# Residual layer mixing an RWKV-style recurrence with sparse and sliding-window attention

A Trainium2 kernel in Tile, and a series of changes to it. Each change is traced through the code, then its result is given.

The kernel normalises and transposes 1024 tokens of width 1024, keeps them as a rounded part `x_hi` and a remainder `x_lo`, and forms each projection from three matmuls per K tile, in `mm3` or, for `wa` and `k0`, in `begun`. `rwkv` makes two passes of 128 channels (two heads of 64) over 16 chunks of 64 tokens, with most working tiles drawn from nine shared `t4` slots and the state carried from chunk to chunk through `psN`. `attention` computes compressed, selected and windowed branches, and `finish` gates, merges and projects them and adds the residual. A `Stream` called `fill` holds projection generators and issues their matmuls in time budgets between the steps of the other phases. Semaphores derived from the order in which the code accesses each tile order the engines and the DMA queues.

## The inputs

The reference program's inputs, by name, type and shape:

~~~text
x: float32 [1, 1024, 1024]
norm_g: float32 [1, 1024]
w_in: float32 [1, 1024, 6808]
b_merge: float32 [1, 3, 1024]
cmp_pe_k: float32 [1, 32, 64]
cmp_w1_k: float32 [1, 2048, 128]
cmp_w2_k: float32 [1, 128, 64]
cmp_pe_v: float32 [1, 32, 64]
cmp_w1_v: float32 [1, 2048, 128]
cmp_w2_v: float32 [1, 128, 64]
swa_sinks: float32 [1, 4]
rwkv_mu: float32 [1, 896]
rwkv_w0: float32 [1, 256]
rwkv_w2: float32 [1, 64, 256]
rwkv_a0: float32 [1, 256]
rwkv_a2: float32 [1, 64, 256]
rwkv_k_k: float32 [1, 256]
rwkv_k_a: float32 [1, 256]
rwkv_r_k: float32 [1, 4, 64]
rwkv_ln_w: float32 [1, 256]
rwkv_ln_b: float32 [1, 256]
rwkv_v0: float32 [0, 256]
rwkv_v1: float32 [0, 256, 32]
rwkv_v2: float32 [0, 32, 256]
proj_a: float32 [1, 512, 1024]
proj_b: float32 [1, 256, 1024]
proj_c: float32 [1, 256, 1024]
w_out: float32 [1, 1024, 1024]
final_g: float32 [1024]
~~~

## The kernel

This version passes the check below. Parts that the changes do not touch are left out, as marked.

~~~python
import math
from contextlib import ExitStack
import concourse.bass as bass
import concourse.tile as tile
from concourse import mybir
from concourse._compat import with_exitstack
from concourse.masks import make_identity
F32 = mybir.dt.float32
F32R = mybir.dt.float32r
BF16 = mybir.dt.bfloat16
AF = mybir.ActivationFunctionType
OP = mybir.AluOpType
AX = mybir.AxisListType
PSUM = bass.MemoryType.PSUM
P = 128
T = 1024
D = 1024
KT = D // P
NH = 512
NB = T // P
CH = 64
NCH = T // CH
HB = CH // 2
G_LORA = (2400, 2400)
G_KK = (1000, 1500)
G_GM = (1390, 840)
G_BK = (600, 600)
G_UV = (190, 280)
G_INV = (15000, 16500)
G_P1 = (1680, 2800)
G_CH = (640, 1040)
G_GN = (2500, 3250)
G_V, G_CM = 13000, 2880
G_Q, G_SCORE, G_OWN, G_FIRST, G_LAST = (1510, 90, 1110), (500, 950, 950), 390, (780, 1390, 1330), (480, 1140, 700)
TB, LATE = 6, 4
CP = 1
WR, WB = 512, 2
G_0, WP, PSP = 0, 1, 0
START = "x:0 wa:0-2 x:1 wa:2-8 k0:0-2 x:2 k0:2-8 x:3 z6 x:4 x:5 x:6 x:7"
SE = 0
RQ = 512
ORDER = (0, 1, 2, 3, 4, 5, 6, 7)
PB, NMB, LAG = 6, 4, 6
NEG = -1e30
LINE = 64
NORM_EPS = 1e-6
GN_EPS = 64e-5
DEC = math.exp(-0.5)
OFF = dict(a_q=0, kv_cmp=512, kv_slc=768, kv_win=1024, gate=1280, a_z=1304, b_q=1816,
           b_kv=2072, b_z=2328, c_shift=2584, c_z=3480, merge=3736)
W_TILES, W_COLS = {}, []
def _tile(name, *ranges):
    W_TILES[name] = len(W_COLS)
    W_COLS.append(ranges)
# ... lines 55 to 76 left out
V_COLS = [(OFF["kv_slc"] + 128, 64), (OFF["kv_win"] + 128, 64),
          (OFF["kv_slc"] + 192, 64), (OFF["kv_win"] + 192, 64),
          (OFF["b_kv"] + 128, 128), (OFF["gate"], 24)]
NV = sum(n for _, n in V_COLS)
VSET = {("slc", 0): 0, ("win", 0): 1, ("slc", 1): 2, ("win", 1): 3, ("b", 0): 4, ("b", 1): 5}
VEC = dict(norm_g=0, b_merge=8, mu_wa=32, mu_r=33, mu_k=35, mu_v=37, w0=39, a0=41, k_k=43,
           k_a=45, r_k=47, ln_w=49, ln_b=51)
NVEC = 53
class Stream:
    def __init__(self):
        self.tasks = []
        self.open = False
        self.due = 0.0
    def add(self, *gens):
        self.tasks += gens
    def run(self, ns):
        self.due += ns
        while self.due > 0 and self.tasks:
            self.open = True
            try:
                self.due -= next(self.tasks[0])
            except StopIteration:
                self.tasks.pop(0)
                self.open = False
    def first(self, *gens):
        i = int(self.open)
        self.tasks[i:i] = gens
    def need(self, *gens):
        while any(g in self.tasks for g in gens):
            dense(self.tasks.pop(0))
            self.open = False
    def finish(self):
        if self.open:
            dense(self.tasks.pop(0))
            self.open = False
    def drain(self):
        self.run(1e12)
def dense(gen):
    for _ in gen:
        pass
def lined(pool, cols, **kw):
    n = LINE // 4
    return pool.tile([P, (cols + n - 1) // n * n], F32, **kw)[:, 0:cols]
@with_exitstack
def trunk(ctx, tc, a, out):
    nc = tc.nc
    pe, act, dve, pool = nc.tensor, nc.scalar, nc.vector, nc.gpsimd
    cst = ctx.enter_context(tc.tile_pool(name="cst", bufs=1))
    edge = ctx.enter_context(tc.tile_pool(name="edge", bufs=1, side="right"))
    rowok = edge.tile([P, 8], F32, name="rowok")[:, 0:1]
    xh_stack = ctx.enter_context(ExitStack())
    xhp = xh_stack.enter_context(tc.tile_pool(name="xh", bufs=1, side="right"))
    wst = ctx.enter_context(tc.tile_pool(name="wst", bufs=2))
    pj_stack = ctx.enter_context(ExitStack())
    gst = pj_stack.enter_context(tc.tile_pool(name="gst", bufs=2))
    pj = pj_stack.enter_context(tc.tile_pool(name="pj", bufs=2, space=PSUM))
# ... lines 133 to 137 left out
    def col(name, i=0, t=vec):
        return t[:, VEC[name] + i:VEC[name] + i + 1]
    def split_w(src, n):
        hi, lo = wst.tile([P, n], F32R, name="wh"), wst.tile([P, n], F32R, name="wl")
        if not isinstance(src, list):
            src = [src[:, i:i + WR] for i in range(0, n, WR)]
        c1 = 0
        for piece in src:
            c = slice(c1, c1 + piece.shape[-1])
            c1 = c.stop
            load_w(wst.tile([P, WR], F32, name="wr", bufs=WB)[:, 0:piece.shape[-1]], piece, hi[:, c], lo[:, c])
        return hi, lo
    def load_w(raw, src, hi, lo):
        nc.sync.dma_start(raw, src)
        act.activation(hi, raw, AF.Copy)
        weng[0].tensor_sub(lo, raw, hi.bitcast(F32))
    weng = [dve]
    x_hi = xhp.tile([P, KT, T], F32R, name="x_hi")
    x_lo = xhp.tile([P, KT, T], F32R, name="x_lo")
    ident = cst.tile([P, P], F32, name="ident")
    make_identity(nc, ident)
    def mm3(ps, lhs, rhs, n):
        cost = max(107.0, ps.shape[-1] / 2.4)
        for k in range(n):
            lh, ll = lhs(k)
            rh, rl = rhs(k)
            pe.matmul(ps, lh, rh, start=k == 0, stop=False)
            yield cost
            pe.matmul(ps, lh, rl, start=False, stop=False)
            yield cost
            pe.matmul(ps, ll, rh, start=False, stop=k == n - 1)
            yield cost
    def weights(name):
        return [w.rearrange("p (k n) -> p k n", k=KT) for w in split_w(a["w"][W_TILES[name]], KT * P)]
    def product(hi, lo, ts, ps):
        return mm3(ps, lambda k: (hi[:, k], lo[:, k]), lambda k: (x_hi[:, k, ts], x_lo[:, k, ts]), KT)
    def project(name, evac, w=None):
        hi, lo = w or weights(name)
        for h in range(2):
            ts = slice(h * NH, (h + 1) * NH)
            ps = pj.tile([P, NH], F32, name="pj")
            yield from product(hi, lo, ts, ps)
            evac(h, ts, ps)
# ... lines 181 to 184 left out
    def zgate(i):
        def evac(h, ts, ps):
            t = gst.tile([P, NH], F32, name="gs")
            act.activation(t, ps, AF.Tanh, scale=0.5)
            dve.scalar_tensor_tensor(t, t, 1.0, ps, op0=OP.add, op1=OP.mult)
            nc.sync.dma_start(z_scr[i, :, ts], t)
        return f"z{i}", evac
    def mgate(br, m):
        def evac(h, ts, ps):
            t = gst.tile([P, NH], F32, name="gs")
            act.activation(t, ps, AF.Tanh, bias=col("b_merge", 8 * br + m, hvec), scale=0.5)
            nc.sync.dma_start(g_scr[br][m // 2][m % 2, :, ts], t)
        return f"m{br}{m}", evac
# ... lines 198 to 204 left out
    pj0 = pj0_stack.enter_context(tc.tile_pool(name="pj0", bufs=1, space=PSUM))
    with tc.tile_pool(name="x0", bufs=1) as x0, tc.tile_pool(name="x0p", bufs=1, space=PSUM) as x0p:
        names, xrs = ("wa", "k0"), []
        ws = {n: [x0.tile([P, KT * P], F32R, name=f"w{i}{n}") for i in range(2)] for n in names}
        act.activation(lined(x0, 1, name="warm"), eps[:, 0:1], AF.Sqrt)
        for step in START.split():
            what, *c = step.split(":")
            if what == "x":
                xrs.append(x0.tile([P, D], F32, name="xr", bufs=6))
                nc.sync.dma_start(xrs[-1], a["x"][len(xrs) * P - P:len(xrs) * P])
            elif what in names:
                c0, c1 = [int(i) for i in c[0].split("-")]
                c = slice(c0 * P, c1 * P)
                load_w(x0.tile([P, (c1 - c0) * P], F32, name=f"raw{step}"), a["w"][W_TILES[what]][:, c], ws[what][0][:, c], ws[what][1][:, c])
            else:
                w6 = weights(what)
        for n in names:
            for h in range(2):
                first[n, h] = pj0.tile([P, NH], F32, name=f"p{n}{h}")
        def normalised(i):
            ts = slice(2 * i * P, 2 * i * P + 2 * P)
            for xr in xrs[2 * i:2 * i + 2]:
                ss = lined(x0, 2, name="ss", bufs=4)
                act.activation(x0.tile([P, D], F32, name="sq", bufs=2), xr, AF.Square, accum_out=ss[:, 0:1])
                act.activation(ss[:, 1:2], ss[:, 0:1], AF.Sqrt, bias=eps[:, 0:1], scale=1.0 / D)
                dve.reciprocal(ss[:, 1:2], ss[:, 1:2])
                dve.tensor_scalar(xr, xr, ss[:, 1:2], None, op0=OP.mult)
            for k2 in range(0, KT, 2):
                tr = x0p.tile([P, 2, 2, P], F32, name="tr", bufs=2)
                for j in range(2):
                    for b in range(2):
                        pe.transpose(tr[:, j, b], xrs[2 * i + b][:, (k2 + j) * P:(k2 + j + 1) * P], ident)
                for j in range(2):
                    k, t = k2 + j, tr[:, j].rearrange("p b t -> p (b t)")
                    act.activation(x_hi[:, k, ts], t, AF.Copy, scale=col("norm_g", k))
                    dve.scalar_tensor_tensor(x_lo[:, k, ts], t, col("norm_g", k), x_hi[:, k, ts].bitcast(F32),
                                             op0=OP.mult, op1=OP.subtract)
        def begun(i):
            h, o = divmod(i, 2)
            ts = slice(2 * i * P, 2 * i * P + 2 * P)
            for k in range(KT):
                for n in names:
                    ps = first[n, h][:, 2 * o * P:2 * o * P + 2 * P]
                    hi, lo = [w[:, k * P:(k + 1) * P] for w in ws[n]]
                    pe.matmul(ps, hi, x_hi[:, k, ts], start=k == 0, stop=False, skip_group_check=True)
                    pe.matmul(ps, lo, x_hi[:, k, ts], start=False, stop=False, skip_group_check=True)
                    pe.matmul(ps, hi, x_lo[:, k, ts], start=False, stop=k == KT - 1, skip_group_check=True)
        fill.add(project(*zgate(6), w6))
        normalised(0)
        for i in range(4):
            if i < 3:
                normalised(i + 1)
            begun(i)
            if i == 1:
                fill.run(5000)
    identb = cst.tile([P, P], BF16, name="identb")
    pool.tensor_copy(identb, ident)
    blk1 = cst.tile([P, P], F32R, name="blk1")
    with tc.tile_pool(name="blk", bufs=1) as bp:
        blk0 = bp.tile([P, P], F32, name="blk0")
# ... lines 265 to 268 left out
    caus = cst.tile([P, P], BF16, name="caus")
# ... lines 270 to 272 left out
    cmpm = cst.tile([P, NB, 64], BF16, name="cmpm")
# ... lines 274 to 276 left out
    seen = cst.tile([P, P], F32, name="seen")
# ... lines 278 to 293 left out
def rwkv(tc, a, first, pj0_stack, ident, blk1, vec, hvec, ovec, eps, col, project, fill, y_scr, z_scr):
    nc = tc.nc
    pe, act, dve, pool = nc.tensor, nc.scalar, nc.vector, nc.gpsimd
    with ExitStack() as st:
        big = st.enter_context(tc.tile_pool(name="rk", bufs=1))
        tmp = st.enter_context(tc.tile_pool(name="rkt", bufs=1))
        def t4(name):
            return tmp.tile([P, T], F32R if name in ("hi", "lo") else F32, name=name, tag="t4", bufs=9)
        def head_sums(ps, hi, lo):
            pe.matmul(ps, blk1, hi, start=True, stop=False)
            pe.matmul(ps, blk1, lo, start=False, stop=True)
        def lower(i, lo, x, hi):
            (dve, pool)[SE >> i & 1].tensor_sub(lo, x, hi.bitcast(F32))
        gmask = big.tile([P, 2, CH], F32, name="gmask")
# ... lines 308 to 312 left out
        keep = big.tile([P, NCH, CH], BF16, name="keep")
        pool.memset(keep, 1.0)
        pool.memset(keep[:, :, 0:1], 0.0)
        wa2 = big.tile([P, 256], F32, name="wa2")
        nc.scalar.dma_start(wa2, a["wa2"])
        def shifted(name, mu, out_tile):
            z = lined(tmp, T + 1, name="z")
            pool.memset(z[:, 0:1], 0.0)
            def evac(h, ts, ps):
                act.activation(z[:, 1 + h * NH:1 + (h + 1) * NH], ps, AF.Copy, scale=col(*mu))
                dve.scalar_tensor_tensor(out_tile[:, ts], ps, col(*mu, ovec), z[:, ts], op0=OP.mult, op1=OP.add)
            if (name, 0) in first:
                for h in range(2):
                    evac(h, slice(h * NH, (h + 1) * NH), first[name, h])
            else:
                fill.finish()
                dense(project(name, evac))
        wa = big.tile([P, T], F32, name="wa")
        shifted("wa", ("mu_wa", 0), wa)
        act.activation(wa[0:64], wa[0:64], AF.Tanh)
        xk0 = t4("xk")
        shifted("k0", ("mu_k", 0), xk0)
        pj0_stack.close()
        ps_g = st.enter_context(tc.tile_pool(name="rkg", bufs=4, space=PSUM))
        ps_c = st.enter_context(tc.tile_pool(name="rkc", bufs=1, space=PSUM))
        def keys(p, xk):
            kk, sq = t4("kk"), t4("sq")
            hl = t4("hi")
            for h in range(2):
                ts = slice(h * NH, (h + 1) * NH)
                dve.tensor_scalar(kk[:, ts], xk[:, ts], col("k_k", p), None, op0=OP.mult)
                act.activation(sq[:, ts], kk[:, ts], AF.Square)
                act.activation(hl[:, 0:NH], sq[:, ts], AF.Copy)
                lower(0, hl[:, NH:], sq[:, ts], hl[:, 0:NH])
                ps = ps_g.tile([P, NH], F32, name="g")
                head_sums(ps, hl[:, 0:NH], hl[:, NH:])
                act.activation(sq[:, ts], ps, AF.Sqrt)
                fill.run(G_KK[p])
            for i in range(0, T, RQ):
                ts = slice(i, i + RQ)
                dve.tensor_scalar(sq[:, ts], sq[:, ts], 1e-12, None, op0=OP.max)
                dve.reciprocal(sq[:, ts], sq[:, ts])
                dve.tensor_mul(kk[:, ts], kk[:, ts], sq[:, ts])
            return xk, kk
        fill.run(G_0)
        for p in range(2):
            if p == 0:
                xk, kk = keys(0, xk0)
            slw, ai = t4("lora"), t4("lora")
            psl = [[ps_g.tile([P, NH], F32, name="g") for h in range(2)] for j in range(2)]
            for h in range(2):
                for j in range(2):
                    rs = slice(64 * j, 64 * j + 64)
                    pe.matmul(psl[j][h], wa2[rs, p * P:(p + 1) * P], wa[rs, h * NH:(h + 1) * NH], start=True, stop=True)
            for j, (o, b) in enumerate(((slw, "w0"), (ai, "a0"))):
                for h in range(2):
                    act.activation(o[:, h * NH:(h + 1) * NH], psl[j][h], AF.Tanh, bias=col(b, p, hvec), scale=0.5)
            dve.tensor_scalar(slw, slw, 0.5 * DEC, 0.5 * DEC, op0=OP.mult, op1=OP.add)
            cl = t4("cl")
            dve.tensor_tensor_scan(cl, keep.rearrange("p c t -> p (c t)"), slw, 0.0, op0=OP.mult, op1=OP.add)
            dcum = t4("dcum")
            act.activation(dcum, cl, AF.Exp, scale=-1.0)
            act.activation(cl, cl, AF.Exp)
            dinv = cl
            fill.run(G_LORA[p])
            AR = big.tile([P, NCH, 2, CH], F32, name="AR")
            BK = big.tile([P, NCH, 2, CH], F32, name="BK")
            def c3(t):
                return t.rearrange("p (c t) -> p c t", t=CH)
            dve.tensor_mul(AR[:, :, 0, 1:], c3(kk)[:, :, 1:], c3(dcum)[:, :, 0:CH - 1])
            dve.tensor_copy(AR[:, :, 0, 0], c3(kk)[:, :, 0])
            dve.scalar_tensor_tensor(kk, ai, 1.0, kk, op0=OP.add, op1=OP.mult)
            dve.scalar_tensor_tensor(BK[:, :, 0], c3(kk), -0.5, c3(dinv), op0=OP.mult, op1=OP.mult)
            dve.tensor_scalar(ai, ai, -1.0, col("k_a", p, hvec), op0=OP.add, op1=OP.mult)
            dve.scalar_tensor_tensor(xk, ai, 1.0, xk, op0=OP.add, op1=OP.mult)
            dve.tensor_mul(BK[:, :, 1], c3(xk), c3(dinv))
            dchunk = big.tile([P, NCH], F32, name="dchunk")
            dve.tensor_copy(dchunk, c3(dcum)[:, :, CH - 1])
            xr = t4("xr")
            shifted(f"r{p}", ("mu_r", p), xr)
            dve.tensor_mul(AR[:, :, 1], c3(xr), c3(dcum))
            dve.scalar_tensor_tensor(xr, xr, col("r_k", p), xk, op0=OP.mult, op1=OP.mult)
            xrl, xrh = t4("lo"), t4("hi")
            act.activation(xrh, xr, AF.Copy)
            lower(1, xrl, xr, xrh)
            xv = tmp.tile([P, CH + T], F32, name="xv")
            pool.memset(xv[:, 0:CH], 0.0)
            shifted(f"v{p}", ("mu_v", p), xv[:, CH:])
            GM = big.tile([P, NCH, 2, 2, CH], F32, name="GM")
            for c0 in range(0, NCH, 4):
                psm = [ps_g.tile([P, 4, P], F32, name="g") for _ in range(2)]
# ... lines 404 to 420 left out
            for h in range(2):
                ts = slice(h * NH, (h + 1) * NH)
                ps = ps_g.tile([P, NH], F32, name="g")
                head_sums(ps, xrh[:, ts], xrl[:, ts])
                dve.tensor_mul(bonus[:, ts], ps, xv[:, CH + h * NH:CH + (h + 1) * NH])
            UV = big.tile([P, NCH, 2, 64], F32, name="UV")
            for c0 in range(0, NCH, 4):
                ps = ps_g.tile([P, 4, P], F32, name="g")
# ... lines 429 to 432 left out
            At = big.tile([CH, NCH, 2, 64], F32, name="At")
            for c8 in range(0, NCH, 8):
                ps = ps_g.tile([P, 8, 64], F32, name="g")
# ... lines 436 to 441 left out
                for c0 in range(c8, c8 + 8, 4):
                    ps = ps_g.tile([P, 4, P], F32, name="g")
# ... lines 444 to 447 left out
            BKt = big.tile([P, NCH, P], F32, name="BKt")
            for c0 in range(0, NCH, 4):
# ... lines 450 to 453 left out
                ps = ps_g.tile([P, 4, P], F32, name="g")
# ... lines 455 to 457 left out
            IV = big.tile([P, NCH, 2, CH], F32, name="IV", tag="BK")
            IV = IV.rearrange("p c j t -> p (c j t)")
            AI = IV[0:64, 0:HB * HB].rearrange("p (s t) -> p s t", t=HB)
            TI = IV[0:64, HB * HB:].rearrange("p (s t) -> p s t", t=HB)
# ... lines 462 to 475 left out
            TT = big.tile([CH, 2 * NCH, CH], F32, name="TT")
# ... lines 477 to 482 left out
            for q in range(2):
                ps = ps_g.tile([P, NCH, HB], F32, name="g")
# ... lines 485 to 488 left out
                ps = ps_g.tile([P, NCH, HB], F32, name="g")
# ... lines 490 to 492 left out
                act.activation(TT[0:HB, q * NCH:(q + 1) * NCH, HB:CH], ps[0:HB], AF.Copy)
                fill.run(G_P1[p])
            TA = big.tile([CH, NCH, 2, 64], F32, name="TA", tag="BK")
            TAT = t4("TAT").rearrange("p (c t) -> p c t", t=CH)
            TB = t4("TB").rearrange("p (c t) -> p c t", t=CH)
            S = t4("S").rearrange("p (c v) -> p c v", v=64)
            pss = []
            for c8 in range(0, NCH, 8):
                psN = ps_c.tile([P, 8, 64], F32, name="psN", bufs=2)
                pss.append(psN)
                psT = ps_g.tile([P, 8, CH], F32, name="g")
                for c in range(c8, c8 + 8):
                    for h in range(2):
                        pe.matmul(psT[64 * h:64 * h + 64, c - c8], At[:, c, h], TT[:, 2 * c + h], start=True, stop=True)
                act.activation(TAT[:, c8:c8 + 8], psT, AF.Copy)
                for c0 in range(c8, c8 + 8, 4):
                    psA = ps_g.tile([P, 4, 2, 64], F32, name="g")
                    psU = ps_g.tile([P, 4, 2, 64], F32, name="g")
# ... lines 511 to 516 left out
                    act.activation(UV[0:64, c0:c0 + 4], psU[CH:P], AF.Copy)
                    fill.run(G_BK[p])
                psB = ps_g.tile([P, 8, 64], F32, name="g")
                for c in range(c8, c8 + 8):
                    for h in range(2):
                        hs = slice(64 * h, 64 * h + 64)
                        pe.matmul(psB[hs, c - c8], TA[:, c, h], BKt[0:64, c, hs], start=True, stop=True)
                act.activation(TB[:, c8:c8 + 8], psB, AF.Copy)
                for c in range(c8, c8 + 8):
                    for h in range(2):
                        hs = slice(64 * h, 64 * h + 64)
                        pe.matmul(psN[hs, c - c8], BKt[:, c, hs], UV[:, c, h], start=c == c8, stop=False,
                                  skip_group_check=True)
                fill.run(G_BK[p])
            pool.memset(S[:, 0], 0.0)
            Sb = big.tile([P, NCH, 2, 64], F32, name="Sb", tag="At")
            pool.memset(Sb[0:64, :, 1], 0.0)
            pool.memset(Sb[64:128, :, 0], 0.0)
            for c in range(NCH - 1):
                ps = pss[c // 8][:, c % 8]
                if c > 0:
                    for h in range(2):
                        hs = slice(64 * h, 64 * h + 64)
                        pe.matmul(ps[hs], TB[hs, c], S[hs, c], start=False, stop=True, skip_group_check=True)
                dve.scalar_tensor_tensor(S[:, c + 1], S[:, c], dchunk[:, c:c + 1], ps, op0=OP.mult, op1=OP.add)
                fill.run(G_CH[p])
            y = t4("y")
            z = t4("oz")
            nc.sync.dma_start(z, z_scr[6 + p])
            for c8 in range(0, NCH, 8):
                for h in range(2):
                    hs = slice(64 * h, 64 * h + 64)
                    act.activation(Sb[hs, c8:c8 + 8, h], S[hs, c8:c8 + 8], AF.Copy)
                ps = ps_g.tile([P, 4, P], F32, name="g")
# ... lines 551 to 558 left out
                psy = ps_g.tile([P, 8, CH], F32, name="g")
                for c in range(c8, c8 + 8):
                    for h in range(2):
                        hs = slice(64 * h, 64 * h + 64)
                        pe.matmul(psy[hs, c - c8], UV[:, c, h], GM[:, c, h, 1], start=True, stop=False)
                        pe.matmul(psy[hs, c - c8], Sb[:, c, h], AR[:, c, 1], start=False, stop=True)
                act.activation(y[:, c8 * CH:(c8 + 8) * CH], psy.rearrange("p c t -> p (c t)"), AF.Copy)
                fill.run(G_CH[p])
            if p == 0:
                xk = t4("xk")
                shifted("k1", ("mu_k", 1), xk)
                later = keys(1, xk)
            for h in range(2):
                ts = slice(h * NH, (h + 1) * NH)
                ps = ps_g.tile([P, NH], F32, name="g")
                ys = t4("hi")
                act.activation(ys[:, NH:], y[:, ts], AF.Copy)
                lower(2, ys[:, 0:NH], y[:, ts], ys[:, NH:])
                head_sums(ps, ys[:, NH:], ys[:, 0:NH])
                dve.scalar_tensor_tensor(y[:, ts], ps, -1.0 / 64, y[:, ts], op0=OP.mult, op1=OP.add)
                ys, sq2 = t4("hi"), t4("sq")[:, 0:NH]
# ... lines 580 to 583 left out
                ps = ps_g.tile([P, NH], F32, name="g")
                head_sums(ps, ys[:, NH:], ys[:, 0:NH])
                act.activation(sq2, ps, AF.Sqrt, bias=eps[:, 1:2], scale=1.0 / 64)
                for i in range(0, NH, min(NH, RQ)):
                    dve.reciprocal(sq2[:, i:i + RQ], sq2[:, i:i + RQ])
                dve.scalar_tensor_tensor(y[:, ts], y[:, ts], col("ln_w", p), sq2, op0=OP.mult, op1=OP.mult)
                dve.scalar_tensor_tensor(y[:, ts], y[:, ts], col("ln_b", p), bonus[:, ts], op0=OP.add, op1=OP.add)
                pool.tensor_mul(y[:, ts], y[:, ts], z[:, ts])
            nc.sync.dma_start(y_scr[p], y)
            if p == 0:
                xk, kk = later
def attention(tc, a, gst, ident, identb, caus, seen, cmpm, rowok, project, mm3, x_hi, x_lo, fill, o_scr):
    nc = tc.nc
    pe, act, dve, pool = nc.tensor, nc.scalar, nc.vector, nc.gpsimd
    with ExitStack() as st:
        qk = st.enter_context(tc.tile_pool(name="qk", bufs=1))
        kv = st.enter_context(tc.tile_pool(name="kv", bufs=1))
        def queries(name):
            q = [qk.tile([P, T], F32R, name="q", bufs=4) for _ in range(2)]
            def evac(h, ts, ps):
                for i in range(2):
                    own, oth = slice(64 * i, 64 * i + 64), slice(64 - 64 * i, 128 - 64 * i)
                    act.activation(q[i][own, ts], ps[own], AF.Copy, scale=0.125)
                    dve.scalar_tensor_tensor(q[i][oth, ts], ps[own], 0.125, q[i][own, ts].bitcast(F32), op0=OP.mult,
                                             op1=OP.subtract)
            return q, project(name, evac)
        def keys(name):
            k = [[qk.tile([P, T], F32R, name="k", bufs=4) for _ in range(2)] for _ in range(2)]
            def evac(h, ts, ps):
                t = gst.tile([P, NH], F32, name="gs")
                act.activation(t, ps, AF.Copy)
                for i in range(2):
                    own, oth = slice(64 * i, 64 * i + 64), slice(64 - 64 * i, 128 - 64 * i)
                    act.activation(k[i][0][own, ts], t[own], AF.Copy)
                    act.activation(k[i][0][oth, ts], t[own], AF.Copy)
                    for o in (own, oth):
                        dve.tensor_sub(k[i][1][o, ts], t[own], k[i][0][own, ts].bitcast(F32))
            return k, project(name, evac)
        def qkeys(kname, *qnames):
            k, *gens = keys(kname)
            q = []
            for n in qnames:
                t, gen = queries(n)
                q += t
                gens.append(gen)
            fill.first(*gens)
            return k, q, gens
        V = kv.tile([P, NB, 6, 2, 64], F32R, name="V")
        gate = kv.tile([P, NB, 24], F32, name="gate")
        with tc.tile_pool(name="wv", bufs=1, side="right") as wvp, \
                tc.tile_pool(name="pjv", bufs=2, space=PSUM) as pjv:
            raw = wvp.tile([P, KT, NV], F32, name="raw")
            hi, lo = [wvp.tile([P, KT, (NV + 15) // 16 * 16], F32R, name=n)[:, :, 0:NV] for n in ("hi", "lo")]
            for k2 in range(0, KT, 2):
                ks = slice(k2, k2 + 2)
                nc.sync.dma_start(raw[:, ks], a["wv"][:, ks])
                act.activation(hi[:, ks], raw[:, ks], AF.Copy)
                dve.tensor_sub(lo[:, ks], raw[:, ks], hi[:, ks].bitcast(F32))
            kb, qb, gens = qkeys("kb", "qb0", "qb1")
            fill.run(G_V)
            for b in range(NB):
                bs = slice(b * P, (b + 1) * P)
                ps = pjv.tile([P, NH], F32, name="pjv")
# ... lines 647 to 652 left out
        ps_s = st.enter_context(tc.tile_pool(name="ps_s", bufs=3, space=PSUM))
        ps_o = st.enter_context(tc.tile_pool(name="ps_o", bufs=1, space=PSUM))
        kcc = kv.tile([P, 2, 2, 64], F32R, name="kcc")
        vcc = kv.tile([P, 2, 2, 64], F32R, name="vcc")
        with tc.tile_pool(name="cm", bufs=1, side="right") as cm:
            x2s = []
            for name, i in (("kc", 0), ("vc", 1)):
                x2 = cm.tile([P, 2, T + 32], F32, name="x2", bufs=2)
# ... lines 661 to 663 left out
                pec = cm.tile([P, 16], F32, name="pec", bufs=2)
                nc.sync.dma_start(pec, a["pe"][i])
                dve.tensor_copy(x2[:, 0, T:T + 32:2], pec)
                def evac(h, ts, ps):
                    for g in range(2):
                        hs = slice(64 * g, 64 * g + 64)
                        dve.tensor_copy(x2[0:64, g, ts], ps[hs])
                        u = slice(max(1, h * NH), (h + 1) * NH)
                        act.activation(x2[64:128, g, u.start - 1:u.stop - 1], x2[0:64, g, u], AF.Copy)
# ... lines 673 to 675 left out
            for i in range(2):
                w1 = cm.tile([P, 16, P], F32, name="w1", bufs=2)
                nc.sync.dma_start(w1, a["w1"][i])
                w2 = cm.tile([P, 64], F32, name="w2", bufs=2)
                nc.sync.dma_start(w2, a["w2"][i])
                ph = ps_o.tile([P, 2, 65], F32, name="tr", bufs=2)
# ... lines 682 to 686 left out
                th = cm.tile([P, 2, 64], F32, name="cth")
                act.activation(th, ph[:, :, 0:64], AF.Tanh, bias=bias[:, 1:2], scale=0.5)
                hb = cm.tile([P, 2, 64], F32, name="hb")
# ... lines 690 to 692 left out
                po = ps_o.tile([P, 2, 64], F32, name="pv")
                if i == 0:
                    w2d = cm.tile([P, 2, 64], F32, name="w2d")
# ... lines 696 to 701 left out
                else:
                    hd = cm.tile([P, 2, 2, 64], F32, name="hd")
                    for d in range(2):
                        dve.tensor_copy(hd[:, :, d], hb)
                    for g in range(2):
                        pe.matmul(po[:, g], hd[:, g].rearrange("p d n -> p (d n)"), w2, start=True, stop=True,
                                  skip_group_check=True)
                    act.activation(vcc[:, :, 0], po, AF.Copy, scale=0.5)
                    dve.scalar_tensor_tensor(vcc[:, :, 1], po, 0.5, vcc[:, :, 0].bitcast(F32), op0=OP.mult,
                                             op1=OP.subtract)
        wk = st.enter_context(tc.tile_pool(name="wk", bufs=2))
        def mask(ps, m):
            pe.matmul(ps, identb, m, start=False, stop=True, skip_group_check=True)
        def emit(pv, i, qs):
            o = wk.tile([P, 4, P], F32, name="o")
            dve.tensor_copy(o, pv)
            ol = wk.tile([64, 4, P], F32, name="ol")
            act.activation(ol, o[64:128], AF.Copy)
            dve.tensor_add(ol, ol, o[0:64])
            nc.sync.dma_start(o_scr[i, :, :, qs].rearrange("h d q -> d h q"), ol)
        late = []
        def flush(n):
            while len(late) > n:
                late.pop(0)()
        def products(pv, v, th, tl, start=False, stop=False):
            pe.matmul(pv, v.rearrange("p j d -> p (j d)"), th, start=start, stop=False, skip_group_check=True)
            pe.matmul(pv, v.rearrange("p j d -> p (j d)"), tl, start=False, stop=stop, skip_group_check=True)
        def transposes(p4, both, prods):
            tr = ps_o.tile([P, 4, P], F32, name="tr", bufs=2)
            for h in range(4):
                pe.transpose(tr[:, h], p4[h], ident)
            th = wk.tile([P, 4, P], F32R, name="th", bufs=TB)
            act.activation(th, tr, AF.Copy)
            tl = wk.tile([P, 4, P], F32R, name="tl", bufs=TB)
# ... lines 736 to 740 left out
            for t, name in ((th, "th"), (tl, "tl")):
                f = wk.tile([P, 4, P], F32R, name=name, bufs=TB)
# ... lines 743 to 750 left out
        def swa_unit(b, kb, qb):
# ... lines 752 to 755 left out
            nm = wk.tile([P, 4, 4], F32, name="nm", bufs=NMB)
            p4 = wk.tile([P, 4, P], F32, name="p", bufs=PB)
            def score(u):
                us = slice(2 * u, 2 * u + 2)
                ps = ps_s.tile([P, 2, nk, P], F32, name="s")
# ... lines 761 to 782 left out
            def block():
                def prods(*parts):
                    pv = ps_o.tile([P, 4, P], F32, name="pv")
                    for j in range(nk):
                        th, tl = parts[2 * j:2 * j + 2]
                        for g in range(2):
                            gs = slice(2 * g, 2 * g + 2)
                            products(pv[:, gs], V[:, b - j, 4 + g], th[:, gs], tl[:, gs], start=j == 0 and g == 0,
                                     stop=j == nk - 1)
                    emit(pv, 2, qs)
                transposes([p4[:, h] for h in range(4)], nk == 2, prods)
# ... lines 794 to 796 left out
        def cmp_unit(g, b, q, pv):
            un = Unit()
            qs = slice(b * P, (b + 1) * P)
            nm = wk.tile([P, 4, 4], F32, name="nm", bufs=NMB)
            p4 = wk.tile([P, 4, 64], F32, name="p", bufs=PB)
            def score():
                ps = ps_s.tile([P, 4, 2, 64], F32, name="s")
# ... lines 804 to 816 left out
            def block():
                tr = ps_o.tile([P, 2, P], F32, name="tr", bufs=2)
                for i in range(2):
                    pe.transpose(tr[:, i], p4[:, 2 * i:2 * i + 2].rearrange("p j n -> p (j n)"), ident)
                t = wk.tile([P, 2, 2, P], F32R, name="th", bufs=TB)
# ... lines 822 to 825 left out
                def prods():
                    pe.matmul(pv[0], vcc[:, g].rearrange("p j d -> p (j d)"), t.rearrange("p i j q -> p (i j) q"),
                              start=False, stop=True, skip_group_check=True)
                    emit(pv[0], g, qs)
# ... lines 830 to 833 left out
        def nsa_unit(g, b, br, ks, q, pv):
# ... lines 835 to 841 left out
            nm = wk.tile([P, 2, 4, 4], F32, name="nm", bufs=NMB)
            ps_of = {}
            own = []
            def weights(h, c):
                t, i = ps_of[h, c]
                return t[:, i]
            def score_own():
                ps = ps_s.tile([P, 4, P], F32, name="s")
                for h in range(4):
                    for j in range(2):
                        pe.matmul(ps[:, h], q[h][:, qs], ks[j][:, qs], start=h == 0 and j == 0, stop=h == 3 and j == 1,
                                  skip_group_check=True)
                own.append(wk.tile([P, 4, P], F32, name="p", bufs=PB))
                act.activation(own[0], ps, AF.Copy)
            def score(c, h0, nh):
                n = min(NH, w - c * NH)
                hs = slice(h0, h0 + nh)
                if h0 % 2 == 0:
                    p = wk.tile([P, max(nh, 2), n], F32, name="p", bufs=PB)
                    for i in range(max(nh, 2)):
                        ps_of[h0 + i, c] = p, i
                ps = ps_s.tile([P, nh, n], F32, name="s")
# ... lines 864 to 877 left out
                if c == nchunk - 1 and h0 + nh == 4:
                    scale()
            def scale():
                gt = gate[:, b, 8 * br + 4 * g:8 * br + 4 * g + 4]
                if nchunk == 2:
# ... lines 883 to 900 left out
            def block(kb_):
                both = wrap and kb_ == 0
                def prods(th, tl, *far):
                    if br == 1 and kb_ == 0:
                        pv.append(ps_o.tile([P, 4, P], F32, name="pv"))
                    s = VSET["slc" if br == 1 else "win", g]
                    products(pv[0], V[:, b if both else k0 + kb_, s], th, tl, start=br == 1 and kb_ == 0)
                    if both:
                        products(pv[0], V[:, k0, s], *far)
                c, o = divmod(kb_ * P, NH)
                transposes([weights(h, c)[:, o:o + P] for h in range(4)], both, prods)
# ... lines 912 to 955 left out
def finish(tc, a, out, eps, split_w, mm3, wst, y_scr, o_scr, z_scr, g_scr):
    nc = tc.nc
    pe, act, dve, pool = nc.tensor, nc.scalar, nc.vector, nc.gpsimd
    KB = ((0, 4), (4, 2), (6, 2))
    GF, GL = (6, 7), {(2, 0): (4,), (2, 2): (5,), (2, 4): (0,), (2, 6): (1,), (1, 0): (2,), (1, 2): (3,)}
    HB_, GB, YB, TT_, OB = 5, 4, 14, 3, 1
    WO = {(1, 2): (4,), (1, 6): (5,), (0, 0): (6, 7), (0, 2): (0, 1), (0, 4): (2, 3)}
    with ExitStack() as st:
        wo = st.enter_context(tc.tile_pool(name="wo", bufs=1, side="right"))
        mxp = st.enter_context(tc.tile_pool(name="mx", bufs=1, side="right"))
        mixed = mxp.tile([P, KT, T], F32, name="mixed")
        fgp = st.enter_context(tc.tile_pool(name="fgp", bufs=1))
        fg = fgp.tile([P, D], F32, name="fg")
        po = st.enter_context(tc.tile_pool(name="op", bufs=4, space=PSUM))
        hp = st.enter_context(tc.tile_pool(name="hp", bufs=2))
        wk = yp = st.enter_context(tc.tile_pool(name="yy", bufs=YB))
        def parts(names, shape, first):
            return [(hp if first else yp).tile(shape, F32R, name=n, tag="ya" if first else "yy") for n in names]
        with tc.tile_pool(name="pp", bufs=4, space=PSUM) as pp:
            def gated(i):
                y_hi, y_lo = parts(("y_hi", "y_lo"), [P, T], i == GF[0])
                y = hp.tile([P, T], F32, name="y", tag="h", bufs=HB_)
# ... lines 978 to 980 left out
                else:
                    z = hp.tile([P, T], F32, name="z", tag="h", bufs=HB_)
# ... lines 983 to 994 left out
            for br in (2, 1, 0):
                i0, n = KB[br]
                for m2 in range(0, 8, 2):
# ... lines 998 to 1000 left out
                    gs = [wk.tile([P, 2, NH], F32, name="g", tag="g", bufs=GB) for _ in range(2)]
# ... lines 1002 to 1005 left out
                    for k in WO.get((br, m2), ()):
                        if k < 4:
                            o_hi[k], o_lo[k] = parts(("o_hi", "o_lo"), [P, D], k == 0)
                        else:
                            o_hi[k], o_lo[k] = [wo.tile([P, D], F32R, name=n, tag=f"wo{k}", bufs=2) for n in ("o_hi", "o_lo")]
                        raw = hp.tile([P, D], F32, name="wor", tag="wor", bufs=OB)
# ... lines 1012 to 1017 left out
                    for m, h in (0, 0), (1, 0), (0, 1), (1, 1):
                        ts = slice(h * NH, (h + 1) * NH)
                        ps = pp.tile([P, NH], F32, name="pp")
# ... lines 1021 to 1025 left out
                        else:
                            t = wk.tile([P, NH], F32, name="t", tag="t", bufs=TT_)
# ... lines 1028 to 1031 left out
        for b in range(NB):
            bs = slice(b * P, (b + 1) * P)
            x = hp.tile([P, D], F32, name="x", tag="h", bufs=HB_)
            nc.sync.dma_start(x, a["x"][bs])
            sq = wk.tile([P, D], F32, name="sq", tag="g", bufs=GB)
            ss = wk.tile([P, 4], F32, name="ss", bufs=2)
            mh, ml = [yp.tile([P, KT, P], F32R, name=n, tag="yy") for n in ("mh", "ml")]
            for ks in (slice(0, 6), slice(6, 8)):
                act.activation(mh[:, ks], mixed[:, ks, bs], AF.Copy, scale=0.5)
                dve.scalar_tensor_tensor(ml[:, ks], mixed[:, ks, bs], 0.5, mh[:, ks].bitcast(F32), op0=OP.mult,
                                         op1=OP.subtract)
            cuts = (0, 512, 768, 1024) if b == NB - 1 else (0, 512, 1024)
            for i, (n0, n1) in enumerate(zip(cuts, cuts[1:])):
                ns = slice(n0, n1)
                ps = po.tile([P, NH], F32, name="op")[:, 0:n1 - n0]
                dense(mm3(ps, lambda k: (mh[:, k], ml[:, k]), lambda k: (o_hi[k][:, ns], o_lo[k][:, ns]), KT))
                dve.tensor_add(x[:, ns], x[:, ns], ps)
                act.activation(sq[:, ns], x[:, ns], AF.Square, accum_out=ss[:, i:i + 1])
                if i:
                    dve.tensor_add(ss[:, 0:1], ss[:, 0:1], ss[:, i:i + 1])
# ... lines 1052 to 1084 left out
def kernel(**inputs):
# ... lines 1086 to 1090 left out
    aps = {k: nc.dram_tensor(k, v.shape, mybir.dt.from_np(v.dtype), kind="ExternalInput").ap()
           for k, v in arrays.items()}
    out = nc.dram_tensor("out", (T, D), F32, kind="ExternalOutput").ap()
# ... lines 1094 to 1098 left out
~~~

## The check

Each version is built for the chip and then run in the instruction-level simulator with its race detector on. The run must end, and the outputs must be finite and agree with the reference within bounds. A version can fail by a data race (a PSUM bank conflict among them), a semaphore race, a deadlock, NaN or inf, wrong values, a read of memory that it has not written, or a refusal by the build. The simulator fills memory that was never written with NaN and refuses most reads of bytes that still belong to an earlier tile. Tile gives a tile its slot at its first write; tiles of one tag take their slots in the order in which the code first writes them, while other ready work may be reordered; a deadlock over slots is found when the kernel is built.

## Change 1, to the kernel above

~~~diff
--- before.py
+++ after.py
@@ -22,7 +22,7 @@
 NCH = T // CH
 HB = CH // 2
 G_LORA = (2400, 2400)
-G_KK = (1000, 1500)
+G_KK = (1500, 6000)
 G_GM = (1390, 840)
 G_BK = (600, 600)
 G_UV = (190, 280)
@@ -337,27 +337,17 @@
         ps_c = st.enter_context(tc.tile_pool(name="rkc", bufs=1, space=PSUM))
         def keys(p, xk):
             kk, sq = t4("kk"), t4("sq")
-            hl = t4("hi")
+            hl = [t4("hi") for _ in range(2)]
             for h in range(2):
                 ts = slice(h * NH, (h + 1) * NH)
                 dve.tensor_scalar(kk[:, ts], xk[:, ts], col("k_k", p), None, op0=OP.mult)
                 act.activation(sq[:, ts], kk[:, ts], AF.Square)
-                act.activation(hl[:, 0:NH], sq[:, ts], AF.Copy)
-                lower(0, hl[:, NH:], sq[:, ts], hl[:, 0:NH])
-                ps = ps_g.tile([P, NH], F32, name="g")
-                head_sums(ps, hl[:, 0:NH], hl[:, NH:])
-                act.activation(sq[:, ts], ps, AF.Sqrt)
-                fill.run(G_KK[p])
-            for i in range(0, T, RQ):
-                ts = slice(i, i + RQ)
-                dve.tensor_scalar(sq[:, ts], sq[:, ts], 1e-12, None, op0=OP.max)
-                dve.reciprocal(sq[:, ts], sq[:, ts])
-                dve.tensor_mul(kk[:, ts], kk[:, ts], sq[:, ts])
-            return xk, kk
+                act.activation(hl[h][:, 0:NH], sq[:, ts], AF.Copy)
+                lower(0, hl[h][:, NH:], sq[:, ts], hl[h][:, 0:NH])
+            return xk, kk, sq, hl
         fill.run(G_0)
+        xk, kk, sq, hl = keys(0, xk0)
         for p in range(2):
-            if p == 0:
-                xk, kk = keys(0, xk0)
             slw, ai = t4("lora"), t4("lora")
             psl = [[ps_g.tile([P, NH], F32, name="g") for h in range(2)] for j in range(2)]
             for h in range(2):
@@ -374,11 +364,15 @@
             act.activation(dcum, cl, AF.Exp, scale=-1.0)
             act.activation(cl, cl, AF.Exp)
             dinv = cl
-            fill.run(G_LORA[p])
             AR = big.tile([P, NCH, 2, CH], F32, name="AR")
             BK = big.tile([P, NCH, 2, CH], F32, name="BK")
             def c3(t):
                 return t.rearrange("p (c t) -> p c t", t=CH)
+            dve.tensor_scalar(sq, sq, 1e-12, None, op0=OP.max)
+            for i in range(0, T, RQ):
+                dve.reciprocal(sq[:, i:i + RQ], sq[:, i:i + RQ])
+            fill.run(G_KK[p])
+            dve.tensor_mul(kk, kk, sq)
             dve.tensor_mul(AR[:, :, 0, 1:], c3(kk)[:, :, 1:], c3(dcum)[:, :, 0:CH - 1])
             dve.tensor_copy(AR[:, :, 0, 0], c3(kk)[:, :, 0])
             dve.scalar_tensor_tensor(kk, ai, 1.0, kk, op0=OP.add, op1=OP.mult)
@@ -591,7 +585,7 @@
                 pool.tensor_mul(y[:, ts], y[:, ts], z[:, ts])
             nc.sync.dma_start(y_scr[p], y)
             if p == 0:
-                xk, kk = later
+                xk, kk, sq, hl = later
 def attention(tc, a, gst, ident, identb, caus, seen, cmpm, rowok, project, mm3, x_hi, x_lo, fill, o_scr):
     nc = tc.nc
     pe, act, dve, pool = nc.tensor, nc.scalar, nc.vector, nc.gpsimd
~~~

The change strips `keys` down to squaring and splitting, returns `sq` and two `hl` tiles, and places the clamp, reciprocal and `kk` scaling after the decay exponentials in the loop. Two things are to be checked: whether `sq` holds the square root of the per-head sums of squares when `dve.reciprocal` reads it, and whether the nine `t4` slots cover every tile live at once.

In `keys`, `act.activation(sq[:, ts], kk[:, ts], AF.Square)` is now the only write to `sq`. The removed lines held `head_sums(ps, hl[:, 0:NH], hl[:, NH:])` and `act.activation(sq[:, ts], ps, AF.Sqrt)`; no added line does either, and the loop only unpacks `hl`. The clamp, `dve.reciprocal` and `dve.tensor_mul(kk, kk, sq)` follow. `sq` is therefore kk² per channel, with no sum over 64 channels and no root, and `kk` becomes 1/kk.

On the slots, `xk0`, `kk`, `sq`, two `hi`, two `lora`, `cl` and `dcum` make exactly nine. The tenth, `xr`, can take the slot of a `hi` last touched by `lower(0, ...)`, earlier in the code, so the slots suffice.

A normalised key has no entry above 1, while a channel of 1e-3 now becomes 1000. `AR[:, :, 0]` and `BK[:, :, 0]` both carry this factor. The chain adds `TB` times `S` into `psN` and feeds the sum to `S[:, c + 1]`, so the growth compounds over the chunks. The `psN` slice passes the fp32 range and turns nonfinite before `dve.scalar_tensor_tensor` reads it.

Verdict: it produces NaN or inf.

Result: the version produced NaN or inf.

~~~text
NonfiniteError: psN_1388 has 6459 nonfinite elements, 78.84521484375%
~~~

## Change 2, to the kernel above

~~~diff
--- before.py
+++ after.py
@@ -31,7 +31,7 @@
 G_CH = (640, 1040)
 G_GN = (2500, 3250)
 G_V, G_CM = 13000, 2880
-G_Q, G_SCORE, G_OWN, G_FIRST, G_LAST = (1510, 90, 1110), (500, 950, 950), 390, (780, 1390, 1330), (480, 1140, 700)
+G_Q, G_SCORE, G_OWN, G_FIRST, G_LAST = (1510, 90, 1110), (500, 950, 950), 390, (780, 1390, 1330), (1000, 1140, 700)
 TB, LATE = 6, 4
 CP = 1
 WR, WB = 512, 2
@@ -367,6 +367,9 @@
             for j, (o, b) in enumerate(((slw, "w0"), (ai, "a0"))):
                 for h in range(2):
                     act.activation(o[:, h * NH:(h + 1) * NH], psl[j][h], AF.Tanh, bias=col(b, p, hvec), scale=0.5)
+            fill.run(G_LORA[p])
+            xr = t4("xr")
+            shifted(f"r{p}", ("mu_r", p), xr)
             dve.tensor_scalar(slw, slw, 0.5 * DEC, 0.5 * DEC, op0=OP.mult, op1=OP.add)
             cl = t4("cl")
             dve.tensor_tensor_scan(cl, keep.rearrange("p c t -> p (c t)"), slw, 0.0, op0=OP.mult, op1=OP.add)
@@ -374,7 +377,6 @@
             act.activation(dcum, cl, AF.Exp, scale=-1.0)
             act.activation(cl, cl, AF.Exp)
             dinv = cl
-            fill.run(G_LORA[p])
             AR = big.tile([P, NCH, 2, CH], F32, name="AR")
             BK = big.tile([P, NCH, 2, CH], F32, name="BK")
             def c3(t):
@@ -388,8 +390,6 @@
             dve.tensor_mul(BK[:, :, 1], c3(xk), c3(dinv))
             dchunk = big.tile([P, NCH], F32, name="dchunk")
             dve.tensor_copy(dchunk, c3(dcum)[:, :, CH - 1])
-            xr = t4("xr")
-            shifted(f"r{p}", ("mu_r", p), xr)
             dve.tensor_mul(AR[:, :, 1], c3(xr), c3(dcum))
             dve.scalar_tensor_tensor(xr, xr, col("r_k", p), xk, op0=OP.mult, op1=OP.mult)
             xrl, xrh = t4("lo"), t4("hi")
@@ -494,7 +494,10 @@
                 fill.run(G_P1[p])
             TA = big.tile([CH, NCH, 2, 64], F32, name="TA", tag="BK")
             TAT = t4("TAT").rearrange("p (c t) -> p c t", t=CH)
-            TB = t4("TB").rearrange("p (c t) -> p c t", t=CH)
+            TB = [t4("TB").rearrange("p (c h t) -> p c h t", c=8, t=CH) for _ in range(2)]
+            for h in range(2):
+                for t in TB:
+                    pool.memset(t[64 * h:64 * h + 64, :, 1 - h], 0.0)
             S = t4("S").rearrange("p (c v) -> p c v", v=64)
             pss = []
             for c8 in range(0, NCH, 8):
@@ -521,7 +524,8 @@
                     for h in range(2):
                         hs = slice(64 * h, 64 * h + 64)
                         pe.matmul(psB[hs, c - c8], TA[:, c, h], BKt[0:64, c, hs], start=True, stop=True)
-                act.activation(TB[:, c8:c8 + 8], psB, AF.Copy)
+                act.activation(TB[c8 // 8][0:64, :, 0], psB[0:64], AF.Copy)
+                dve.tensor_copy(TB[c8 // 8][64:128, :, 1], psB[64:128])
                 for c in range(c8, c8 + 8):
                     for h in range(2):
                         hs = slice(64 * h, 64 * h + 64)
@@ -535,9 +539,8 @@
             for c in range(NCH - 1):
                 ps = pss[c // 8][:, c % 8]
                 if c > 0:
-                    for h in range(2):
-                        hs = slice(64 * h, 64 * h + 64)
-                        pe.matmul(ps[hs], TB[hs, c], S[hs, c], start=False, stop=True, skip_group_check=True)
+                    pe.matmul(ps, TB[c // 8][:, c % 8].rearrange("p h t -> p (h t)"), S[:, c], start=False, stop=True,
+                              skip_group_check=True)
                 dve.scalar_tensor_tensor(S[:, c + 1], S[:, c], dchunk[:, c:c + 1], ps, op0=OP.mult, op1=OP.add)
                 fill.run(G_CH[p])
             y = t4("y")
~~~

The change computes `xr` before the decay scan, stores `TB` as two zero-padded block-diagonal tiles so each chain step takes one full-height matmul, and adjusts budgets. Two things are to be checked: whether each `TB` tile has its off-diagonal blocks zeroed and diagonal blocks filled from `psB` before the chain reads it, and whether the nine `t4` slots suffice with `xr` earlier and `TB` doubled.

Each `TB` tile is [128, 1024], viewed as 8 chunks by 2 by 64. The memsets clear `[0:64, :, 1]` and `[64:128, :, 0]` of both tiles; for each `c8`, ACT writes `[0:64, :, 0]` and DVE writes `[64:128, :, 1]` from `psB`. These four regions make up the whole tile, and all are written in code before the chain, so its matmul waits for them. With `out = lhsT.T @ rhs`, output row 64h+t sums over all 128 partitions, and the zeros remove the other head. `psN` is 8·64·4 = 2048 bytes, one bank. The `BKt`–`UV` matmuls have already set its written bits in all four quadrants, so `start=False` adds, as the Trainium skill's PSUM page states.

Around the scan the live `t4` tiles are at most `xk`, `kk`, `slw`, `ai`, `xr`, `cl` and `dcum`: seven, since `sq` and `hi` of `keys` have had their last access. The chain holds `bonus`, `TAT`, two `TB` and `S`, five in place of four. `xr` is first read by `AR[:, :, 1]`, which still follows its write. Nine slots cover both points.

Verdict: it passes the check.

Result: the version passed the check.

## Change 3, on top of change 2

~~~diff
--- before.py
+++ after.py
@@ -21,8 +21,8 @@
 CH = 64
 NCH = T // CH
 HB = CH // 2
-G_LORA = (2400, 2400)
-G_KK = (1000, 1500)
+G_LORA = (5200, 7440)
+G_KK = (3870, 9360)
 G_GM = (1390, 840)
 G_BK = (600, 600)
 G_UV = (190, 280)
@@ -30,8 +30,8 @@
 G_P1 = (1680, 2800)
 G_CH = (640, 1040)
 G_GN = (2500, 3250)
-G_V, G_CM = 13000, 2880
-G_Q, G_SCORE, G_OWN, G_FIRST, G_LAST = (1510, 90, 1110), (500, 950, 950), 390, (780, 1390, 1330), (1000, 1140, 700)
+G_V, G_CM = 5600, 2880
+G_Q, G_SCORE, G_OWN, G_FIRST, G_LAST = (1510, 90, 1110), (500, 950, 950), 390, (780, 1390, 1330), (480, 1140, 700)
 TB, LATE = 6, 4
 CP = 1
 WR, WB = 512, 2
@@ -613,14 +613,12 @@
         def keys(name):
             k = [[qk.tile([P, T], F32R, name="k", bufs=4) for _ in range(2)] for _ in range(2)]
             def evac(h, ts, ps):
-                t = gst.tile([P, NH], F32, name="gs")
-                act.activation(t, ps, AF.Copy)
                 for i in range(2):
                     own, oth = slice(64 * i, 64 * i + 64), slice(64 - 64 * i, 128 - 64 * i)
-                    act.activation(k[i][0][own, ts], t[own], AF.Copy)
-                    act.activation(k[i][0][oth, ts], t[own], AF.Copy)
+                    act.activation(k[i][0][own, ts], ps[own], AF.Copy)
                     for o in (own, oth):
-                        dve.tensor_sub(k[i][1][o, ts], t[own], k[i][0][own, ts].bitcast(F32))
+                        dve.tensor_sub(k[i][1][o, ts], ps[own], k[i][0][own, ts].bitcast(F32))
+                    act.activation(k[i][0][oth, ts], k[i][0][own, ts].bitcast(F32), AF.Copy)
             return k, project(name, evac)
         def qkeys(kname, *qnames):
             k, *gens = keys(kname)
@@ -639,7 +637,7 @@
             hi, lo = [wvp.tile([P, KT, (NV + 15) // 16 * 16], F32R, name=n)[:, :, 0:NV] for n in ("hi", "lo")]
             for k2 in range(0, KT, 2):
                 ks = slice(k2, k2 + 2)
-                nc.sync.dma_start(raw[:, ks], a["wv"][:, ks])
+                nc.scalar.dma_start(raw[:, ks], a["wv"][:, ks])
                 act.activation(hi[:, ks], raw[:, ks], AF.Copy)
                 dve.tensor_sub(lo[:, ks], raw[:, ks], hi[:, ks].bitcast(F32))
             kb, qb, gens = qkeys("kb", "qb0", "qb1")
@@ -716,12 +714,10 @@
         def mask(ps, m):
             pe.matmul(ps, identb, m, start=False, stop=True, skip_group_check=True)
         def emit(pv, i, qs):
-            o = wk.tile([P, 4, P], F32, name="o")
-            dve.tensor_copy(o, pv)
-            ol = wk.tile([64, 4, P], F32, name="ol")
-            act.activation(ol, o[64:128], AF.Copy)
-            dve.tensor_add(ol, ol, o[0:64])
-            nc.sync.dma_start(o_scr[i, :, :, qs].rearrange("h d q -> d h q"), ol)
+            o = wk.tile([64, 4, P], F32, name="o")
+            act.activation(o, pv[64:128], AF.Copy)
+            dve.tensor_add(o, pv[0:64], o)
+            nc.sync.dma_start(o_scr[i, :, :, qs].rearrange("h d q -> d h q"), o)
         late = []
         def flush(n):
             while len(late) > n:
~~~

The change makes `keys` in `attention` and `emit` read PSUM without a staging copy, moves the `raw` loads to the scalar queue, and retunes fill budgets. Two things are to be checked: whether `k[i][0]` and `k[i][1]` receive matching rounded values and remainders in both partition halves, and whether `emit` adds both halves of `pv` before its bank is reused.

For i = 0 `own` is partitions 0:64, for i = 1 it is 64:128. ACT writes the rounded `ps[own]` into `k[i][0][own, ts]`; two `dve.tensor_sub` then write `ps[own]` minus that value into both halves of `k[i][1]`. The last activation copies the rounded half to `oth`, and rounding a rounded value leaves it unchanged. Both halves thus hold the same rounded value and the same remainder, and h = 0, 1 covers all 1024 columns. Each subtraction has one PSUM and one SBUF input, within the Trainium skill's PSUM limit of one PSUM tensor input.

`pv` is [128, 4, 128] fp32, 2048 bytes and one bank, with one slot in `ps_o`. ACT copies `pv[64:128]` into `o`, and `dve.tensor_add(o, pv[0:64], o)` waits for that write and adds the other half element for element. The slot is released only after both readers, so the next `pv`'s first matmul follows them. The store reads `o` after the add, and `o` has two slots. `raw` is still read only after its load, now issued from ACT. `G_LORA`, `G_KK` and `G_V` are spent in `rwkv` and `attention`, where `x_hi` and `x_lo` are complete, so the moved generator matmuls read no unwritten column.

Verdict: it passes the check.

Result: the version passed the check.

## Change 4, on top of change 3

~~~diff
--- before.py
+++ after.py
@@ -21,8 +21,8 @@
 CH = 64
 NCH = T // CH
 HB = CH // 2
-G_LORA = (5200, 7440)
-G_KK = (3870, 9360)
+G_LORA = (2400, 2400)
+G_KK = (1000, 1500)
 G_GM = (1390, 840)
 G_BK = (600, 600)
 G_UV = (190, 280)
@@ -30,8 +30,8 @@
 G_P1 = (1680, 2800)
 G_CH = (640, 1040)
 G_GN = (2500, 3250)
-G_V, G_CM = 5600, 2880
-G_Q, G_SCORE, G_OWN, G_FIRST, G_LAST = (1510, 90, 1110), (500, 950, 950), 390, (780, 1390, 1330), (480, 1140, 700)
+G_V, G_CM = 13000, 2880
+G_Q, G_SCORE, G_OWN, G_FIRST, G_LAST = (1510, 90, 1110), (500, 950, 950), 390, (780, 1390, 1330), (1000, 1140, 700)
 TB, LATE = 6, 4
 CP = 1
 WR, WB = 512, 2
@@ -239,12 +239,12 @@
                     act.activation(x_hi[:, k, ts], t, AF.Copy, scale=col("norm_g", k))
                     dve.scalar_tensor_tensor(x_lo[:, k, ts], t, col("norm_g", k), x_hi[:, k, ts].bitcast(F32),
                                              op0=OP.mult, op1=OP.subtract)
-        def begun(i):
+        def begun(i, n2=1):
             h, o = divmod(i, 2)
-            ts = slice(2 * i * P, 2 * i * P + 2 * P)
+            ts = slice(2 * i * P, 2 * (i + n2) * P)
             for k in range(KT):
                 for n in names:
-                    ps = first[n, h][:, 2 * o * P:2 * o * P + 2 * P]
+                    ps = first[n, h][:, 2 * o * P:2 * (o + n2) * P]
                     hi, lo = [w[:, k * P:(k + 1) * P] for w in ws[n]]
                     pe.matmul(ps, hi, x_hi[:, k, ts], start=k == 0, stop=False, skip_group_check=True)
                     pe.matmul(ps, lo, x_hi[:, k, ts], start=False, stop=False, skip_group_check=True)
@@ -254,9 +254,11 @@
         for i in range(4):
             if i < 3:
                 normalised(i + 1)
-            begun(i)
+            if i < 2:
+                begun(i)
             if i == 1:
-                fill.run(5000)
+                fill.run(5500)
+        begun(2, 2)
     identb = cst.tile([P, P], BF16, name="identb")
     pool.tensor_copy(identb, ident)
     blk1 = cst.tile([P, P], F32R, name="blk1")
@@ -1039,7 +1041,7 @@
                 act.activation(mh[:, ks], mixed[:, ks, bs], AF.Copy, scale=0.5)
                 dve.scalar_tensor_tensor(ml[:, ks], mixed[:, ks, bs], 0.5, mh[:, ks].bitcast(F32), op0=OP.mult,
                                          op1=OP.subtract)
-            cuts = (0, 512, 768, 1024) if b == NB - 1 else (0, 512, 1024)
+            cuts = (0, 512, 896, 1024) if b == NB - 1 else (0, 512, 1024)
             for i, (n0, n1) in enumerate(zip(cuts, cuts[1:])):
                 ns = slice(n0, n1)
                 ps = po.tile([P, NH], F32, name="op")[:, 0:n1 - n0]
~~~

The change restores earlier fill budgets, merges the last two `begun` calls into one 512-column pass, raises one `fill.run` to 5500, and moves a final column cut to 896. Two things are to be checked: whether `begun(2, 2)` covers exactly the columns of `first[n, 1]` left to compute, and whether `fill.run(5500)` issues only `z6` matmuls whose `x_hi` and `x_lo` columns `normalised` has already written.

`divmod(2, 2)` gives h = 1, o = 0, so `begun(2, 2)` takes `ts` 512:1024 and columns 0:512 of `first[n, 1]`. It stands after the loop, where `normalised(3)` has been issued at i = 2. The merged pass covers exactly the remaining half, from written data.

`mm3` charges 512/2.4 = 213.3 ns for a matmul, and one half of `z6` is 8 K tiles times 3, 24 matmuls or 5120 ns. `self.due` starts at 0.0, so 5500 still leaves 380 after the 24th. `run` therefore resumes `project`, which calls `evac` for h = 0 and opens h = 1 with `ts` 512:1024.

This happens at i = 1, after `normalised(0)`, `normalised(1)` and `normalised(2)` have written columns 0:768. Columns 768:1024 come from `normalised(3)`, issued later, so no dependency makes the matmul wait for them. The 25th matmul is `pe.matmul(ps, lh, rh, start=k == 0, stop=False)` with `rh` = `x_hi[:, 0, 512:1024]`. It reads 256 columns not yet written; the 26th would do the same to `x_lo`, but `mm3` issues the `x_hi` product first.

Verdict: it reads memory that it has not written, or goes out of bounds.

Result: the version read memory that it had not written, or went out of bounds.

~~~text
RuntimeError: Attempt to read data for sbuf tensor x_hi_79 (id: 9) accessed memory that's partially uninitialized
~~~

## Change 5, on top of change 3

~~~diff
--- before.py
+++ after.py
@@ -21,8 +21,8 @@
 CH = 64
 NCH = T // CH
 HB = CH // 2
-G_LORA = (5200, 7440)
-G_KK = (3870, 9360)
+G_LORA = (2400, 2400)
+G_KK = (1000, 1500)
 G_GM = (1390, 840)
 G_BK = (600, 600)
 G_UV = (190, 280)
@@ -30,8 +30,8 @@
 G_P1 = (1680, 2800)
 G_CH = (640, 1040)
 G_GN = (2500, 3250)
-G_V, G_CM = 5600, 2880
-G_Q, G_SCORE, G_OWN, G_FIRST, G_LAST = (1510, 90, 1110), (500, 950, 950), 390, (780, 1390, 1330), (480, 1140, 700)
+G_V, G_CM = 13000, 2880
+G_Q, G_SCORE, G_OWN, G_FIRST, G_LAST = (1510, 90, 1110), (500, 950, 950), 390, (780, 1390, 1330), (1000, 1140, 700)
 TB, LATE = 6, 4
 CP = 1
 WR, WB = 512, 2
@@ -373,10 +373,15 @@
             dve.tensor_scalar(slw, slw, 0.5 * DEC, 0.5 * DEC, op0=OP.mult, op1=OP.add)
             cl = t4("cl")
             dve.tensor_tensor_scan(cl, keep.rearrange("p c t -> p (c t)"), slw, 0.0, op0=OP.mult, op1=OP.add)
+            dprev = slw
+            pool.tensor_sub(dprev, cl, slw)
+            act.activation(dprev, dprev, AF.Exp, scale=-1.0)
             dcum = t4("dcum")
             act.activation(dcum, cl, AF.Exp, scale=-1.0)
             act.activation(cl, cl, AF.Exp)
             dinv = cl
+            fill.run(G_LORA[p])
+            dve.tensor_scalar(ai, ai, 0.5, 0.5, op0=OP.mult, op1=OP.add)
             AR = big.tile([P, NCH, 2, CH], F32, name="AR")
             BK = big.tile([P, NCH, 2, CH], F32, name="BK")
             def c3(t):
~~~

The change computes `dprev` in place of `slw` on the pool engine and ACT, rescales `ai` by half plus half, adds a second `fill.run(G_LORA[p])`, and resets budgets. Two things are to be checked: whether `pool.tensor_sub` reads `cl` and `slw` after the scan and before `cl` is exponentiated, and whether every later use of `ai` applies the constants that suit its rescaled value.

`dve.tensor_tensor_scan` reads `slw` and writes `cl`. `pool.tensor_sub(dprev, cl, slw)` comes next in code, so it waits for the scan before it reads `cl` and overwrites `slw`. `act.activation(cl, cl, AF.Exp)` stands after it and waits for that read. The order holds, and apart from its own `AF.Exp` no printed line reads `dprev`: `AR[:, :, 0, 1:]` still takes the shifted `dcum`.

`ai` leaves the `lora` activation as t, the tanh of half its argument. The added `dve.tensor_scalar(ai, ai, 0.5, 0.5, op0=OP.mult, op1=OP.add)` turns it into s = (t + 1)/2. The later lines keep constants made for t. `kk` is multiplied by `ai` plus 1.0 and `BK[:, :, 0]` by -0.5: for t that is -(t + 1)/2 = -s, now it is -(s + 1)/2. At t = 0 the factor is -0.75 in place of -0.5.

The second use fails as well. `dve.tensor_scalar(ai, ai, -1.0, col("k_a", p, hvec), op0=OP.add, op1=OP.mult)` now forms (s - 1) = (t - 1)/2, halving the correction to `xk`. Both halves of `BK` are finite and wrong in both passes, and so is the recurrence built on them.

Verdict: it gives wrong values.

Result: the version gave wrong values.

~~~text
output 0 (1, 1024, 1024): relative error 3.441e-01 (under 2e-2 is asked for); farthest at (0, 610, 146): 5.341642379760742 for -5.8436174392700195
~~~
